# A change to a kernel

A Trainium2 kernel in raw Bass. Each change is traced through the code before it is run; then its result is given, and at the end why.

## The inputs

From the reference program:

~~~python
D_MODEL = 1024
BATCH = 1
SEQ = 512
DEPTH = 2
RW_HEADS = 8
RW_HEAD_DIM = 64
RW_WIDTH = RW_HEADS * RW_HEAD_DIM
RW_DECAY_RANK = 64
RW_ICLR_RANK = 64
RW_GATE_RANK = 128
RW_COLS = 3 * RW_WIDTH + RW_DECAY_RANK + RW_ICLR_RANK + RW_GATE_RANK
RW_GN_EPS = 64e-5
RET_HEADS = 4
RET_QK_DIM = 64
RET_V_DIM = 128
RET_QK_WIDTH = RET_HEADS * RET_QK_DIM
RET_V_WIDTH = RET_HEADS * RET_V_DIM
RET_COLS = 2 * RET_QK_WIDTH + 2 * RET_V_WIDTH
RET_CHUNK = 128
ROPE_BASE = 10000.0
SG_GROUPS = 4
SG_CHUNK = 128
SG_WIDTH = 512
SG_GROUP_DIM = SG_WIDTH // SG_GROUPS
SG_COLS = 2 * SG_WIDTH
N_BRANCH = 3
BRANCH_WIDTH = 512
GATE_COLS = N_BRANCH * D_MODEL
IN_COLS = RW_COLS + RET_COLS + SG_COLS + GATE_COLS
D_FF = 2816
CONV_WIDTH = 3
EPS = 1e-6
N_HEADS = 4
HEAD_DIM = 64
BR_WIDTH = N_HEADS * HEAD_DIM
N_BRANCH_2 = 5
N_MEM = 256
ROPE_THETA = 10000.0
Q_BLOCK = 128
DSA_TOPK_MAX = 256
IDX_HEADS = 4
IDX_DIM = 32
KV_LATENT = 128
NSA_KV_DIM = 64
CMP_LEN = 32
CMP_STRIDE = 16
def setup_inputs(seed=0):
    out = dict(first_inputs(seed))
    for name, value in second_inputs(seed + 1).items():
        if name != "x":
            out[name + "_2"] = value
    return out
def setup_inputs(seed=0):
    import zlib
    import numpy as np
    out = dict(_drawn_inputs(seed))
    spreads = {}
    factors = {'rw_w_up': 8.0,
     'rw_a0': 4.8,
     'rw_k_k': 4.971,
     'rw_k_a': 4.233,
     'rw_lnx_g': 4.426,
     'rw_lnx_b': 8.0,
     'sg_ln_g': 5.07,
     'sg_ln_b': 8.0,
     'ffn_conv_b': 3.88,
     'norm_g_2': 3.821,
     'kv_norm_2': 8.0,
     'nsa_pe_k_2': 8.0,
     'nsa_pe_v_2': 3.962,
     'nsa_wc1_k_2': 2.726,
     'nsa_wc2_k_2': 2.73,
     'mem_norm_2': 8.0,
     'final_norm_2': 2.788}
    for name, (base, spread) in spreads.items():
        noise = np.random.default_rng([zlib.crc32(name.encode()), seed]).standard_normal(out[name].shape)
        drawn = base * np.exp(spread * noise) if base else spread * noise
        out[name] = jnp.asarray(drawn.astype(out[name].dtype))
    for name, factor in factors.items():
        out[name] = (out[name] * factor).astype(out[name].dtype)
    return out
~~~

## The kernel

This version passes the check below. Parts that the changes do not touch are left out, as marked.

~~~python
from contextlib import ExitStack, contextmanager
import numpy as np
import concourse.bass as bass
import concourse.mybir as mybir
F32 = mybir.dt.float32
F32R = mybir.dt.float32r
I32 = mybir.dt.int32
ALU = mybir.AluOpType
ACT = mybir.ActivationFunctionType
AX = mybir.AxisListType
P = 128
T = 512
# ... lines 13 to 16 left out
NCH = T // CH
# ... lines 18 to 28 left out
    at, out = 0, {}
# ... lines 30 to 93 left out
class Own:
    def __init__(self, engine, sem):
        self.engine, self.sem, self.n = engine, sem, 0
# ... lines 97 to 101 left out
    def tell(self, sem):
        self.settle()
        self.engine.sem_inc(sem, 1)
# ... lines 105 to 112 left out
    sems = {name: stack.enter_context(nc.semaphore(f"{name}_{side}")) for name in names if not (landed and name in LANDED)}
# ... lines 114 to 122 left out
def slot(core, s, width):
    return core.slots[:, s * width:(s + 1) * width]
def load_ahead(sp, sems, core, split, unit, blocks, landed):
    sp.wait_ge(sems["split"], split)
    for n in range(RING):
        sp.dma_start(slot(core, n, blocks * P), unit(n)).then_inc(landed[n], 16)
def stream(sp, sems, core, unit, count, blocks=KD, ring=RING, freed="split", ahead=False):
# ... lines 130 to 142 left out
def high_part(act, sems, core, s, half):
    width = s[1]
    act.copy(core.wh[:, half, 0:width], slot(core, s[0], s[1])[:, 0:width]).then_inc(sems["rounded"], 1)
def low_part(dve, sems, core, s, half):
    width = s[1]
    dve.tensor_tensor(core.wl[:, half, 0:width], slot(core, s[0], s[1])[:, 0:width],
                      core.wh[:, half, 0:width].bitcast(F32), ALU.subtract).then_inc(sems["split"], 1)
# ... lines 150 to 156 left out
def first_high(act, sems, core, raw, tile=0):
    act.copy(core.wh[:, tile, 0:FIRST * P], raw[:, 0:FIRST * P]).then_inc(sems["first_rounded"], 1)
def other_high(act, sems, core, raw, tile=0):
    act.copy(core.wh[:, tile, FIRST * P:KD * P], raw[:, FIRST * P:KD * P]).then_inc(sems["rounded"], 1)
def first_low(dve, sems, core, raw, tile=0):
    dve.wait_ge(sems["first_rounded"], 1)
    at = slice(0, FIRST * P)
    dve.tensor_tensor(core.wl[:, tile, at], raw[:, at], core.wh[:, tile, at].bitcast(F32), ALU.subtract).then_inc(sems["first_split"], 1)
def other_low(dve, sems, core, raw, tile=0):
    dve.wait_ge(sems["rounded"], tile + 1)
    at = slice(FIRST * P, KD * P)
    dve.tensor_tensor(core.wl[:, tile, at], raw[:, at], core.wh[:, tile, at].bitcast(F32), ALU.subtract).then_inc(sems["split"], 1)
def await_first(pe, sems, k, tile=0):
# ... lines 170 to 172 left out
        pe.wait_ge(sems["split"], tile + 1)
# ... lines 174 to 184 left out
        .then_inc(sems["split"], 1)
# ... lines 186 to 195 left out
        pe.wait_ge(sems["split"], n + 1)
# ... lines 197 to 199 left out
def three_passes(pe, bank, core, half, h_ready=None, firsts=None, first=0):
# ... lines 201 to 205 left out
        mm = block_passes(pe, bank, core, half, k, core.hh[:, k, :], core.hl[:, k, :], k == 0, k == KD - 1)
# ... lines 207 to 211 left out
def project(pe, sems, core, count, h_ready=None, first=0):
    def tile(s, split, evacuated, h_ready=None):
        if h_ready is None:
            pe.wait_ge(sems["split"], split)
# ... lines 216 to 259 left out
def spread_root(pe, sems, core, first=0, bank=7):
    for c in range(NCH):
        mm = pe.matmul(core.banks[bank][:, c * CH:(c + 1) * CH], core.by_token[:, first + c:first + c + 1].to_broadcast([P, P]),
                       core.eye[:, :], start=True, stop=True)
    mm.then_inc(sems["spread"], 1)
OPENING = ["spread", "root_ready", "u_rounded", "u_split", *FIRSTS]
def opening_round(act, sems, core, gain, high, first=0):
# ... lines 267 to 286 left out
def start_loads(sp, sems, core, start, unit):
    def x(n):
        sp.dma_start(core.x[:, 2 * n:2 * n + 2, :], start.x[:, 2 * n:2 * n + 2, :]).then_inc(sems[f"x{n}"], 16)
    def weights(n):
        sp.dma_start(slot(core, n, KD * P), unit(n)).then_inc(sems[LANDED[n]], 16)
# ... lines 292 to 347 left out
def opening_split(dve, sems, core, gain, high, low, first=0):
    if first:
        dve.sem_inc(sems["split"], 1)
# ... lines 351 to 362 left out
def norm_scale(dve, sems, own, x, root, gain, out, tiles=KD):
# ... lines 364 to 407 left out
def rwkv(nc, core, layer, b, units, loads, y, landed, first_gates, first, start=None):
    par, small, con, banks = core.par, core.small, core.con, core.banks
# ... lines 410 to 457 left out
        at = CONST1[name] + l * RCH
# ... lines 459 to 468 left out
    with phase(nc, *LANDED, "projected", "evacuated", "scaled", "mixed", "rounded", "split", *NORM, *OPENING, "params", "x_spilled",
# ... lines 470 to 472 left out
               "own", "own_act", *(START if start is not None else ()), landed=landed) as (block, sems):
        @block.sync
        def _(sp):
# ... lines 476 to 493 left out
                sp.wait_ge(sems["split"], s - RING + 1)
                load(s)
                spill(s - 6)
            sp.wait_ge(sems["split"], count - 2)
# ... lines 498 to 508 left out
        def _(pe):
# ... lines 510 to 517 left out
                    pe.wait_ge(sems["split"], s + 1)
# ... lines 519 to 544 left out
            def lora_product(j):
                lo, m = 64 * (j % 2), j // 2
# ... lines 547 to 652 left out
                        pe.wait_ge(sems["y_out"], 2 * c)
# ... lines 654 to 716 left out
                    pe.wait_ge(sems["y_out"], 4 * (g - 1))
# ... lines 718 to 747 left out
        def _(act):
# ... lines 749 to 768 left out
            def product(j):
                m = j // 2 if j < 8 else j % 4
                act.wait_ge(sems["prep_mm"], j + 1)
                bank = banks[2 + j % 6][:, :]
# ... lines 773 to 828 left out
                steps(("tail", n))
# ... lines 830 to 860 left out
        def _(pool):
# ... lines 862 to 869 left out
        def _(dve):
            own = Own(dve, sems["own"])
# ... lines 872 to 884 left out
            for s in range(RW_TILES):
                bank = tile_bank(s)[:, :]
# ... lines 887 to 990 left out
                dve.tensor_copy(y[:, 0:2, t], banks[6][:, 0:P].rearrange("p (i n) -> p i n", i=2)).then_inc(sems["y_out"], 1)
                dve.tensor_copy(y[:, 2:4, t], second_kind(banks[6])).then_inc(sems["y_half"], 1)
                dve.wait_ge(sems["y_half"], c + 1)
                dve.tensor_tensor(y[:, 2:4, t], y[:, 2:4, t], second_kind(banks[7]), ALU.add).then_inc(sems["y_out"], 1)
# ... lines 995 to 1038 left out
            dve.wait_ge(sems["y_out"], 2 * NRC)
# ... lines 1040 to 1049 left out
class Extra:
    def __init__(self, unit, first, count, slots, banks, staging, early=(), first_slot=0, kept=None):
        self.unit, self.first, self.count, self.banks, self.staging = unit, first, count, banks, staging
# ... lines 1053 to 1055 left out
    def bank(self, t):
# ... lines 1057 to 1078 left out
def extra_transfers(sp, sems, core, e, begun=False, spilled=0, before_last=None):
# ... lines 1080 to 1085 left out
        sp.wait_ge(sems["split"], t - RING + 1)
# ... lines 1087 to 1095 left out
def extra_products(pe, sems, core, e, name):
    for n in range(e.pe_at, min(e.pe_at + e.blocks[name], KD * e.count)):
        t, k = divmod(n, KD)
        if k == 0:
            pe.wait_ge(sems["split"], t + 1)
            if t >= len(e.banks):
                pe.wait_ge(sems["evacuated"], t - len(e.banks) + 1)
        mm = block_passes(pe, e.bank(t)[:, :], core, t % 2, k, core.hh[:, k, :], core.hl[:, k, :], k == 0, k == KD - 1)
        if k == KD - 1:
            mm.then_inc(sems["projected"], 1)
    e.pe_at += e.blocks[name]
def extra_high(act, sems, core, e, t):
    if t < e.count:
        if t < e.skip:
            act.wait_ge(e.early[t][1], e.early[t][2])
        else:
            act.wait_ge(sems[LANDED[(t - e.skip) % RING]], 16 * (1 + (t - e.skip) // RING))
        if t >= 2:
            act.wait_ge(sems["projected"], t - 1)
        act.copy(core.wh[:, t % 2, 0:KD * P], e.raw(core, t)).then_inc(sems["rounded"], 1)
def extra_evacuations(act, sems, core, e, name):
    while e.act_at < e.done.get(name, 0):
        t = e.act_at
        act.wait_ge(sems["projected"], t + 1)
        if t >= 2 and not e.keeps(t):
            act.wait_ge(sems[SPILLED[t % 2]], 16 * (t // 2))
        act.copy(e.stage(t), e.bank(t)[:, :]).then_inc(sems["evacuated"], 1)
        e.act_at += 1
def extra_highs(act, sems, core, e, name):
    while e.high_at < e.done.get(name, 0):
        extra_high(act, sems, core, e, e.high_at + 2)
        e.high_at += 1
# ... lines 1128 to 1131 left out
            .then_inc(sems["split"], 1)
def extra_lows(dve, sems, core, e, name):
    while e.dve_at < e.done.get(name, 0):
        extra_low(dve, sems, core, e, e.dve_at + 2)
        e.dve_at += 1
def branches(nc, core, b, y_rw, y, y_sg, e, first_gates):
    con, banks, ident, par, small = core.con_b, core.banks, core.ident, core.par, core.small_b
# ... lines 1139 to 1150 left out
    with phase(nc, *EXTRA, "tables", "qk_landed", "v_landed", "sv_landed", "su_landed", "g_landed", "small_landed", "mean_mm",
# ... lines 1152 to 1156 left out
        def _(sp):
# ... lines 1158 to 1181 left out
        def _(pe):
# ... lines 1183 to 1224 left out
            for c in range(NCH):
# ... lines 1226 to 1228 left out
                if c < NCH - 1:
                    for h in range(4):
                        m, lo = h // 2, 64 * (h % 2)
# ... lines 1232 to 1235 left out
                    pe.wait_ge(sems["y_out"], 2 * c)
                for half in range(2):
                    for m in range(2):
                        h, lo = 2 * m + half, 64 * half
# ... lines 1240 to 1275 left out
        def _(act):
# ... lines 1277 to 1316 left out
                    act.copy(y[:, half::2, c * CH:(c + 1) * CH], wide(banks[(1, 7)[half]][:, 0:256], 2)).then_inc(sems["y_out"], 1)
# ... lines 1318 to 1351 left out
        def _(dve):
            own = Own(dve, sems["own"])
            scale = 64 ** -0.5
# ... lines 1355 to 1376 left out
                dve.wait_ge(sems["y_out"], 2 * (c + 1))
# ... lines 1378 to 1400 left out
                    dve.tensor_tensor(wide(b["scores"][:, c, :], 4)[:, h::2, :], wide(banks[2 + 2 * (c % 2) + h][:, 0:256], 2),
                                      wide(table("ret_decay", 512), 4)[:, h::2, :], ALU.mult).then_inc(sems["score_out"], 1)
# ... lines 1403 to 1405 left out
                    extra_lows(dve, sems, core, e, ("scores", 1))
# ... lines 1407 to 1420 left out
            bias = small[:, SMALL1B["sg_b"]:SMALL1B["sg_b"] + 512].rearrange("p (n o i) -> p n o i", n=4, o=1).to_broadcast([P, 4, NCH, P])
# ... lines 1422 to 1448 left out
                    extra_lows(dve, sems, core, e, (("scores", 3), ("y", 1))[c])
# ... lines 1450 to 1468 left out
def merge(nc, core, layer, gates, branch, out_units, ys, highs, lows, blocks, merged, gate, part, following, stored, reload, loads=(), ahead=None, last_stored=None):
    n_br = len(ys)
    kept = stored.shape[2]
    own = n_br - kept
    per = own + 1
    count = KD * per
    banks, x = core.banks, core.x
# ... lines 1476 to 1479 left out
    with nc.sbuf_tensor(f"squares{core.count}", [P, 3, T], F32) as core.squares, \
# ... lines 1481 to 1484 left out
        def width(n):
# ... lines 1486 to 1492 left out
        def _(sp):
# ... lines 1494 to 1511 left out
                sp.wait_ge(sems["split"], n - RING + 1)
# ... lines 1513 to 1523 left out
        def _(pe):
# ... lines 1525 to 1527 left out
                    pe.wait_ge(sems["split"], n + 1)
# ... lines 1529 to 1547 left out
                pe.wait_ge(sems["split"], n + 1)
# ... lines 1549 to 1563 left out
        def _(act):
# ... lines 1565 to 1614 left out
        def _(dve):
# ... lines 1616 to 1619 left out
                                      ALU.subtract).then_inc(sems["split"], 1)
# ... lines 1621 to 1679 left out
def ffn(nc, core, up_units, down_units, conv, high, low, landed, following, loads, rope=None, final=None, ahead=None):
    par, banks, x = core.par, core.banks, core.x
# ... lines 1682 to 1685 left out
    with nc.sbuf_tensor(f"squares{core.count}", [P, 3, T], F32) as core.squares, \
# ... lines 1687 to 1689 left out
        def width(n):
# ... lines 1691 to 1697 left out
        def _(sp):
# ... lines 1699 to 1701 left out
                sp.wait_ge(sems["split"], min(n - RING + 2, count) if n < count + RING else n - RING + 1)
# ... lines 1703 to 1717 left out
        def _(pe):
# ... lines 1719 to 1722 left out
                pe.wait_ge(sems["split"], n + 1)
# ... lines 1724 to 1742 left out
        def _(act):
# ... lines 1744 to 1790 left out
        def _(dve):
            own = Own(dve, sems["own"])
# ... lines 1793 to 1796 left out
                                      ALU.subtract).then_inc(sems["split"], 1)
# ... lines 1798 to 1805 left out
            for n in range(count):
                bank, c = banks[n % 4], conv[:, n % 4, :]
# ... lines 1808 to 1848 left out
def final_norm(nc, core, gain, out):
    with phase(nc, "normed", "stored", "spread") as (block, sems):
        @block.sync
        def _(sp):
# ... lines 1853 to 1857 left out
        def _(dve):
# ... lines 1859 to 1863 left out
        def _(pe):
# ... lines 1865 to 1873 left out
def split_weights(nc, core, blocks=KD, like=None):
    core.count = core.count + 1
# ... lines 1876 to 1878 left out
        core.wh = stack.enter_context(nc.sbuf_tensor(f"weights_high{core.count}", [P, 2, blocks * P], F32R))
        core.wl = stack.enter_context(nc.sbuf_tensor(f"weights_low{core.count}", [P, 2, blocks * P], F32R))
        yield
def block1_layer(nc, core, layer, w, positions, start=None):
    with ExitStack() as outer:
        def buf(stack, name, shape, dt=F32):
            return stack.enter_context(nc.sbuf_tensor(f"{name}{layer}", [P] + shape, dt))
        h_at = next_address(nc)
        core.hh, core.hl = buf(outer, "h_high1", [KD, T], F32R), buf(outer, "h_low1", [KD, T], F32R)
# ... lines 1888 to 1890 left out
        core.con = buf(outer, "con1_sb", [NCONST1])
# ... lines 1892 to 1927 left out
        merged, part = y_rs, y_rw[:, 2:4, :]
        def units(name, count):
            return lambda n: w[name][layer * count + n]
        one, other = core.landed[0:2]
        with split_weights(nc, core, 12), nc.sbuf_tensor(f"y_high1{layer}", [P, 12, T], F32R) as y_high, \
                nc.sbuf_tensor(f"y_low1{layer}", [P, 12, T], F32R) as y_low, nc.sbuf_tensor(f"gate1{layer}", [P, 4, T], F32) as gate, \
                nc.sbuf_tensor(f"stored1{layer}", [P, 2, 1, T], F32) as stored:
# ... lines 1935 to 1940 left out
    with nc.sbuf_tensor(f"h_high2{layer}", [P, KD, T], F32R) as core.hh, nc.sbuf_tensor(f"h_low2{layer}", [P, KD, T], F32R) as core.hl, \
            nc.sbuf_tensor(f"ffn_high{layer}", [P, FFN_TILES, T], F32R) as f_high, nc.sbuf_tensor(f"ffn_low{layer}", [P, FFN_TILES, T], F32R) as f_low, \
            nc.sbuf_tensor(f"conv{layer}", [P, 4, T], F32) as conv, split_weights(nc, core, DOWN):
# ... lines 1944 to 1953 left out
def by_tiles(w, rows):
    L, _, n = w.shape
# ... lines 1956 to 2009 left out
SCALE = 64 ** -0.5
# ... lines 2011 to 2020 left out
    at = np.arange(896)[None, :] - 384
# ... lines 2022 to 2037 left out
        self.whole, self.angle, self.turns = (placed(name, [4, T], dt, 4 * n)[:, :, :] for n, (name, dt) in
                                              enumerate((("whole_turns", I32), ("angles", F32), ("turns", F32))))
# ... lines 2040 to 2113 left out
def final_inverse(dve, sems, core, own):
# ... lines 2115 to 2120 left out
    own.tell(sems["scaled_f"])
# ... lines 2122 to 2133 left out
def project2(nc, core, units, b, p, gain, tmp, u_high, u_low, loads, landed, first_gates, first, last_gain=None):
    con, small, par, banks, tables = b["con"], core.small, core.par, core.banks, b["tables"]
    tl, count = TILES2, IN2_TILES
# ... lines 2137 to 2163 left out
    with phase(nc, *LANDED, "projected", "evacuated", "scaled", "rounded", "split", *NORM, *OPENING, "params", "x_normed", "x_spilled",
# ... lines 2165 to 2177 left out
        def _(sp):
            def spill():
                sp.dma_start(core.x_spill, core.x[:, :, :]).then_inc(sems["x_spilled"], 16)
            def swap(r):
                x, half, _, rows = turning[r]
# ... lines 2183 to 2197 left out
            for n in range(RING, count):
                sp.wait_ge(sems["split"], n - RING + 1)
                sp.dma_start(slot(core, n % RING, KD * P), units(n)).then_inc(sems[LANDED[n % RING]], 16)
                if n == 8:
                    sp.wait_ge(sems["sc_mm"], 1)
                    sp.dma_start(tile("idx_k")[32:64, :], tile("idx_k")[0:32, :]).then_inc(sems["index_copied"], 16)
# ... lines 2204 to 2240 left out
        def _(pe):
# ... lines 2242 to 2246 left out
            def values(name, done):
                for i in range(4):
                    for m in range(2):
                        mm = pe.transpose(banks[6 + i // 2][:, (i % 2) * 256 + m * P:(i % 2) * 256 + (m + 1) * P],
                                          p[:, tl[name] + m, i * P:(i + 1) * P], core.eye[:, :])
                mm.then_inc(sems[done], 1)
            def compressed(j):
                for half in range(2):
                    lo, row = 64 * half, 32 * (j % 4)
# ... lines 2256 to 2259 left out
            def beside(n):
                if n == 2:
                    await_tile(pe, "idx_k")
# ... lines 2263 to 2267 left out
                if n == 8:
# ... lines 2269 to 2271 left out
                    pe.matmul(banks[6][:, :], core.ones[:, :], tmp[:, 2, :], start=True, stop=True).then_inc(sems["ckv_sum"], 1)
                if n in INDEX_AT:
                    i, turn_n = INDEX_AT[n], INDEX_ORDER.index(INDEX_AT[n])
                    if turn_n == 0:
                        pe.wait_ge(sems["turned"], TURNED.index("idx_k") + 1)
# ... lines 2277 to 2280 left out
                    for h in range(4):
                        pe.matmul(banks[rel_banks[h]][:, 0:(i + 1) * P], tile("idx_q")[32 * h:32 * h + 32, i * P:(i + 1) * P],
                                  tile("idx_k")[32 * h:32 * h + 32, 0:(i + 1) * P], start=True, stop=True).then_inc(sems["rel_mm"], 1)
# ... lines 2284 to 2356 left out
            for n in range(count):
# ... lines 2358 to 2361 left out
                if n > first:
                    pe.wait_ge(sems["split"], n + 1)
# ... lines 2364 to 2378 left out
        def _(act):
            own = Own(act, sems["own_act"])
            def beside(n):
# ... lines 2382 to 2393 left out
                if n == 10:
# ... lines 2395 to 2400 left out
                    own.tell(sems["f_exped"])
# ... lines 2402 to 2411 left out
                if n == 17:
# ... lines 2413 to 2417 left out
                    act.mul(turned_f, banks[4][0:NH, :], -1.0 / SCALE).then_inc(sems["f_scaled"], 1)
                if n == 19:
# ... lines 2420 to 2422 left out
                    own.tell(sems["va_out"])
                for at, mm, turned, done in ((21, "fv_mm", "tm_fv", "fv_out"), (23, "sv_mm", "tm_sv", "sv_out")):
                    if n == at:
# ... lines 2426 to 2428 left out
                        own.tell(sems[done])
# ... lines 2430 to 2481 left out
        def _(dve):
# ... lines 2483 to 2515 left out
            def beside(n):
                if n == 4:
# ... lines 2518 to 2520 left out
                    own.tell(sems["f_biased"])
                if n in TURN_AT:
                    r = TURN_AT.index(n)
                    x, _, at, rows = turning[r]
# ... lines 2525 to 2532 left out
                    own.tell(sems["turned"])
                if n == 10:
# ... lines 2535 to 2539 left out
                    own.tell(sems["ckv_normed"])
                if n == 12:
# ... lines 2542 to 2544 left out
                    own.tell(sems["f_logged"])
                if n == 17:
# ... lines 2547 to 2550 left out
                    own.tell(sems["f_summed"])
# ... lines 2552 to 2575 left out
                if n == 26:
# ... lines 2577 to 2585 left out
                    own.tell(sems["placed"])
# ... lines 2587 to 2608 left out
def attention(nc, core, b, pairs, forgotten, e, first_gates):
# ... lines 2610 to 2622 left out
    def width(s):
# ... lines 2624 to 2628 left out
    with phase(nc, *EXTRA, "forgotten", "logit_mm", "masked", "exped", "inverted", "ready", "scaled", "t_mm", "t_out", "pv_mm",
               "y_out", "own", landed=core.landed[1]) as (block, sems):
        @block.sync
        def _(sp):
# ... lines 2633 to 2640 left out
        def _(pe):
            def logits(s):
                if not has(s):
                    return
                part, i = pair(s), steps[s][1]
                if s >= 2:
                    pe.wait_ge(sems["masked"], s - 1)
                w = width(s)
                for h in range(2):
                    mm = pe.matmul(banks[2 * (s % 2) + h][:, 0:w], part["q"][half(h), i * P:(i + 1) * P], part["k"][half(h), 0:w],
                                   start=True, stop=True)
                mm.then_inc(sems["logit_mm"], 1)
# ... lines 2653 to 2663 left out
            def values(s):
                if not has(s):
                    return
                part, i = pair(s), steps[s][1]
                pe.wait_ge(sems["t_out"], 2 * s + 2)
                done = sum(f < s for f in finished)
                if part["first"] and done:
                    pe.wait_ge(sems["y_out"], done)
                last = blocks(s)[-1]
                for rows, at in blocks(s):
                    for h in range(2):
                        mm = pe.matmul(banks[6][half(h), i * P:(i + 1) * P], part["values"](h, at // P), turned[0:rows, s % 2, h, at:at + P],
                                       start=(part["first"] and at == 0), stop=(part["last"] and (rows, at) == last))
                mm.then_inc(sems["pv_mm"], 1)
            for d in around:
                transposes(2 * d)
                extra_products(pe, sems, core, e, ("between", d))
                transposes(2 * d + 1)
                extra_products(pe, sems, core, e, ("turned", d))
# ... lines 2683 to 2686 left out
                extra_products(pe, sems, core, e, ("last", d))
        @block.scalar
        def _(act):
# ... lines 2690 to 2697 left out
            def evacuate(s):
                if not has(s):
                    return
                if s >= 2:
                    act.wait_ge(sems["pv_mm"], s - 1)
# ... lines 2703 to 2707 left out
            def scale(s):
# ... lines 2709 to 2712 left out
                act.mul(l, l, stats[:, s % 4, 5:6]).then_inc(sems["scaled"], 1)
            extra_high(act, sems, core, e, 0)
            extra_high(act, sems, core, e, 1)
            for d in around:
                extra_evacuations(act, sems, core, e, ("last", d - 1))
# ... lines 2718 to 2721 left out
                extra_highs(act, sems, core, e, ("last", d - 1))
                scale(2 * d + 2)
                scale(2 * d + 3)
            extra_evacuations(act, sems, core, e, ("last", around[-1]))
        @block.vector
        def _(dve):
            own = Own(dve, sems["own"])
            def mask(s):
# ... lines 2730 to 2736 left out
                w = width(s)
# ... lines 2738 to 2743 left out
                for h in range(2):
                    own(dve.tensor_tensor_reduce(out=probs[s % 4][:, h, 0:w], in0=banks[2 * (s % 2) + h][:, 0:w],
                                                 in1=pair(s)["mask"](h, steps[s][1]), scale=1.0, scalar=NEG * 1e-5, op0=ALU.add,
                                                 op1=ALU.max, accum_out=stats[:, s % 4, h:h + 1]))
                own.settle()
                dve.tensor_scalar(stats[:, s % 4, 2:4], stats[:, s % 4, 0:2], -SCALE, None, ALU.mult).then_inc(sems["masked"], 1)
            def normalise(s):
# ... lines 2751 to 2753 left out
                sums = stats[:, s % 4, 4:6]
                own(dve.tensor_scalar(sums, sums, 1e-30, None, ALU.max))
                own.settle()
                own(dve.reciprocal(sums, sums))
                own.settle()
                if pair(s)["row"] is not None:
                    own(dve.tensor_tensor(sums, sums, pair(s)["row"](steps[s][1]), ALU.mult))
                own.tell(sems["inverted"])
                l = probs[s % 4][:, 0, 0:width(s)]
                dve.tensor_scalar(l, l, stats[:, s % 4, 4:5], None, ALU.mult).then_inc(sems["ready"], 1)
            def output(s):
                if has(s) and s in finished:
                    dve.wait_ge(sems["pv_mm"], s + 1)
                    dve.tensor_tensor(pair(s)["out"], banks[6][:, :], pair(s)["z"], ALU.mult).then_inc(sems["y_out"], 1)
            extra_low(dve, sems, core, e, 0)
            for d in around:
                output(2 * d - 1)
# ... lines 2771 to 2773 left out
                    extra_low(dve, sems, core, e, 1)
                normalise(2 * d + 2)
                normalise(2 * d + 3)
                extra_lows(dve, sems, core, e, ("last", d - 1))
            dve.wait_ge(sems["y_out"], len(finished))
def stick_breaking(nc, core, b, p, e, following):
    con, banks = b["con"], core.banks
# ... lines 2781 to 2794 stand in the diff
            def load_following(t):
                sp.dma_start(following.raw(core, t), following.unit(following.first + t)).then_inc(core.landed[1][t], 16)
            def others():
                for t in range(1, RING):
                    sp.wait_ge(sems["split"], e.skip + t)
                    load_following(t)
            for t in range(e.skip, e.count):
                extra_load(sp, sems, core, e, t)
            load_following(0)
# ... lines 2804 to 2919 stand in the diff
    for d in range(-2, steps // 2 + 1):
        n = BESIDE_LATER[d - 12] if 12 <= d < steps // 2 else 0
        between, turned, last = (0, 0, 4) if d < 0 else (2, 3, 3) if d < 12 else (n // 2, n - n // 2, 0)
        slots += [(("between", d), between), (("turned", d), turned), (("last", d), last)]
    return slots
class TwoBuffers:
    def __init__(self, queries, others):
        self.queries, self.others = queries, others
    def __getitem__(self, at):
        rows, tiles, tokens = at
        if isinstance(tiles, slice):
# ... lines 2931 to 2934 left out
def block2_layer(nc, core, layer, w, con, tables):
    with ExitStack() as outer:
        def buf(stack, name, shape, dt=F32, rows=P):
            return stack.enter_context(nc.sbuf_tensor(f"{name}{layer}", [rows] + shape, dt))
        tl = TILES2
# ... lines 2940 to 2944 left out
        extra_high = nc.alloc_sbuf_tensor_at(f"extra_high{layer}", [P, 2, KD * P], F32R,
# ... lines 2946 to 2951 left out
        b["tm_fv"], b["tm_sv"] = (p[:, tl[n]:tl[n] + 2, :].rearrange("p a (c n) -> p (a c) n", c=2) for n in ("fox_v", "sb_v"))
        b["tm_kv"], b["tm_s"] = wide(p[:, tl["vs_vw"], :], 4), buf(inner, "tm_s", [4, N_SCALARS])
# ... lines 2954 to 2959 left out
        def stored_gate(t):
            return gates(t // N_STORED * N_BR2 + N_BR2 - N_STORED + t % N_STORED)
        with split_weights(nc, core, like=h_at), nc.sbuf_tensor(f"norm_tmp3{layer}", [P, 4, T], F32) as tmp:
# ... lines 2963 to 2969 left out
                return scored[:, start:start + (i + 1) * P]
            b["score"] = score
            project2(nc, core, lambda n: w["in2"][layer * IN2_TILES + n], b, p,
                     core.par[:, PAR2["norm"]:PAR2["norm"] + KD] if layer else core.both_gains[:, :], tmp, u_high, u_low,
                     loads, core.landed[0], stored_gate, 1 if layer else 0, None if layer else core.gains[:, 0:KD])
        x_flat = core.x[:, :, :].rearrange("p a t -> p (a t)")
        beside_stick = 5
# ... lines 2977 to 2996 stand in the diff
                b["probs"] = [buf(scratch, f"probs{n}", [2, T]) for n in range(4)]
                b["probsT"] = core.ring[:, 6 * T:10 * T].rearrange("p (a h t) -> p a h t", a=2, h=2)
                def causal(i):
                    at = CONST2["causal"] + 384 - i * P
                    return con[:, at:at + (i + 1) * P]
                def grow(i):
                    return (i + 1) * P
                def pair(name, m, k, values, mask, keys=grow, diagonal=None, row=None, first=True, last=True):
                    return {"q": p[:, tl[name + "_q"] + m, :], "k": k, "values": values, "mask": mask, "keys": keys,
                            "diagonal": diagonal, "row": row, "first": first, "last": last,
                            "out": p[:, tl[name + "_q"] + m, :], "z": p[:, tl[name + "_z"] + m, :]}
                forgotten = [p[:, tl[n], :] for n in ("ckv", "idx_q")] + [b["cum"][:, n, :] for n in range(2)]
                pairs = []
                for m in range(2):
# ... lines 3011 to 3015 left out
                    pairs.append(pair("nsa", m, p[:, tl["ks"], :], lambda h, j: b["tm_kv"][:, j, 0:64], lambda h, i: causal(i),
                                      row=gate(1), first=False, last=False))
                    pairs.append(pair("nsa", m, p[:, tl["kw"], :], lambda h, j: b["tm_kv"][:, j, 64:128], lambda h, i: causal(i),
                                      row=gate(2), first=False))
                def head(values, m):
                    return lambda h, j: values[:, j, (2 * m + h) * 64:(2 * m + h + 1) * 64]
                for m in range(2):
                    pairs.append(pair("fox", m, p[:, tl["fox_k"] + m, :], head(b["tm_fv"], m),
# ... lines 3024 to 3031 left out
                core.slots = core.ring
# ... lines 3033 to 3038 left out
        with split_weights(nc, core, 2 * N_BR2), nc.sbuf_tensor(f"y_high2{layer}", [P, 10, T], F32R) as y_high, \
                nc.sbuf_tensor(f"y_low2{layer}", [P, 10, T], F32R) as y_low, nc.sbuf_tensor(f"part2{layer}", [P, 2, T], F32) as part, \
                nc.sbuf_tensor(f"stored2{layer}", [P, 2, N_STORED, T], F32) as stored:
            ys, highs, lows = ([a[:, 2 * n:2 * n + 2, :] for n in range(N_BR2)] for a in (queries, y_high, y_low))
            merge(nc, core, layer, gates, lambda d: w["branch2"][layer * KD + d], lambda d: w["out2"][layer * KD + d], ys, highs, lows, 2,
                  merged, gate, part, following, stored, ((core.x[:, :, :], core.x_spill),), loads, None if following is None else
# ... lines 3045 to 3079 left out
def program(nc, w, positions, out):
# ... lines 3081 to 3087 left out
    with ExitStack() as stack:
        def buf(ctx, name, shape):
            return ctx.enter_context(nc.sbuf_tensor(name, [P] + shape, F32))
# ... lines 3091 to 3093 left out
        core.landed = [[stack.enter_context(nc.semaphore(f"{side}_{name}")) for name in LANDED] for side in ("one", "other", "third")]
# ... lines 3095 to 3141 left out
~~~

## The check

Each version is built for the chip and then run in the instruction-level simulator with its race detector on. The run must end, and the outputs must be finite and agree with the reference within bounds. A version can fail by a data race, a semaphore race, a deadlock, NaN or inf, wrong values, a read of memory that it has not written, or a refusal by the build. The simulator fills memory that was never written with NaN and refuses most reads of bytes that still belong to an earlier tile.

## Change 1, to the kernel above

~~~diff
--- before.py
+++ after.py
@@ -2781,14 +2781,18 @@
     tl = TILES2
     width = [T - j * P for j in range(4)]
     at = [sum(width[:j]) for j in range(5)]
-    zs, soft = b["z"], b["soft"]
     suffix, strict01, strict_neg = (con[:, CONST2[n]:CONST2[n] + P] for n in ("suffix", "strict01", "strict_neg"))
-    def span(buf, h, j):
-        return buf[:, h % 2, at[j]:at[j + 1]]
     cum, tails = [(4, 0), (5, 0), (6, 0), (6, 256)], b["tails"]
-    def z_bank(j):
-        at = 384 if j == 3 else 0
-        return banks[(0, 1, 2, 1)[j]][:, at:at + width[j]]
+    def zs(h):
+        return b["z"][h]
+    def soft(h):
+        return b["soft"][h % 3]
+    def part(buf, j):
+        return buf[:, at[j]:at[j + 1]]
+    def z_bank(h, j):
+        start = 384 if j == 3 else 0
+        return banks[((0, 2, 0, 2), (1, 7, 1, 7))[h % 2][j]][:, start:start + width[j]]
+    made = {(h, j): n + 1 for n, (j, h) in enumerate([(j, h) for j in (0, 1, 3, 2) for h in range(2)])}
     with phase(nc, *EXTRA, "z_mm", "z_out", "logged", "soft", "tails", "cum_mm", "less", "weights", "pv_mm", "y_out", "own", "own_act") as (block, sems):
         @block.sync
         def _(sp):
@@ -2804,116 +2808,156 @@
             extra_transfers(sp, sems, core, e, begun=True, before_last=others)
         @block.tensor
         def _(pe):
-            def logits(h):
-                m, lo = h // 2, 64 * (h % 2)
-                q, k = p[lo:lo + 64, tl["sb_q"] + m, :], p[lo:lo + 64, tl["sb_k"] + m, :]
-                for j in range(4):
-                    if h and j == 0:
-                        pe.wait_ge(sems["z_out"], 4 * h)
-                    if j == 3:
-                        extra_products(pe, sems, core, e, ("first", h - 1))
-                        pe.wait_ge(sems["z_out"], 4 * h + 2)
-                    pe.matmul(z_bank(j), k[:, j * P:(j + 1) * P], q[:, j * P:], start=True, stop=True)\
-                        .then_inc(sems["z_mm"], 1)
-            logits(0)
-            extra_products(pe, sems, core, e, "lead")
-            for h in range(4):
-                m, lo = h // 2, 64 * (h % 2)
-                if h < 3:
-                    logits(h + 1)
+            def logits(m, js):
+                for j in js:
+                    for h in (2 * m, 2 * m + 1):
+                        lo = 64 * (h % 2)
+                        q, k = p[lo:lo + 64, tl["sb_q"] + m, :], p[lo:lo + 64, tl["sb_k"] + m, :]
+                        pe.matmul(z_bank(h, j), k[:, j * P:(j + 1) * P], q[:, j * P:], start=True, stop=True)\
+                            .then_inc(sems["z_mm"], 1)
+            def sums(h):
                 pe.wait_ge(sems["soft"], h + 1)
                 if h:
                     pe.wait_ge(sems["less"], h)
                 for j in range(4):
                     bank, c = cum[j]
-                    pe.matmul(banks[bank][:, c:c + width[j]], suffix, span(soft, h, j), start=True, stop=(j == 3))
+                    pe.matmul(banks[bank][:, c:c + width[j]], suffix, part(soft(h), j), start=True, stop=(j == 3))
                     if j == 2:
-                        pe.matmul(banks[bank][:, c + P:c + 2 * P], core.ones[:, :], span(soft, h, 3), start=False, stop=True)
+                        pe.matmul(banks[bank][:, c + P:c + 2 * P], core.ones[:, :], part(soft(h), 3), start=False, stop=True)
                 pe.wait_ge(sems["tails"], h + 1)
                 for j in (1, 0):
                     bank, c = cum[j]
-                    tail = (tails[:, P:3 * P], tails[:, 0:P])[j]
-                    pe.matmul(banks[bank][:, c + P:c + 2 * P], core.ones[:, :], span(soft, h, j + 1)[:, 0:P], start=False, stop=False)
+                    tail = (tails[h % 2][:, P:3 * P], tails[h % 2][:, 0:P])[j]
+                    pe.matmul(banks[bank][:, c + P:c + 2 * P], core.ones[:, :], part(soft(h), j + 1)[:, 0:P], start=False, stop=False)
                     mm = pe.matmul(banks[bank][:, c + 2 * P:c + width[j]], core.ones[:, :], tail, start=False, stop=True)
                 mm.then_inc(sems["cum_mm"], 1)
-                extra_products(pe, sems, core, e, h)
-                if h:
-                    pe.wait_ge(sems["y_out"], h)
-                pe.wait_ge(sems["weights"], h + 1)
+            def values(m):
+                pe.wait_ge(sems["weights"], 2 * m + 2)
                 for j in range(4):
-                    mm = pe.matmul(banks[7][lo:lo + 64, j * P:], b["tm_sv"][:, j, h * 64:(h + 1) * 64],
-                                   span(zs, h, j), start=(j == 0), stop=(j == 3))
+                    for h in (2 * m, 2 * m + 1):
+                        lo = 64 * (h % 2)
+                        mm = pe.matmul(banks[7][lo:lo + 64, j * P:], b["tm_sv"][:, j, h * 64:(h + 1) * 64],
+                                       part(zs(h), j), start=(j == 0), stop=(j == 3))
                 mm.then_inc(sems["pv_mm"], 1)
+            logits(0, (0, 1, 3))
+            extra_products(pe, sems, core, e, "lead")
+            pe.wait_ge(sems["z_out"], 4)
+            logits(0, (2,))
+            extra_products(pe, sems, core, e, "gap")
+            pe.wait_ge(sems["z_out"], 8)
+            logits(1, (0, 1, 3))
+            sums(0)
+            extra_products(pe, sems, core, e, "sums0")
+            pe.wait_ge(sems["z_out"], 12)
+            logits(1, (2,))
+            sums(1)
+            extra_products(pe, sems, core, e, "sums1")
+            pe.wait_ge(sems["z_out"], 14)
+            values(0)
+            extra_products(pe, sems, core, e, "values")
+            sums(2)
+            extra_products(pe, sems, core, e, "sums2")
+            sums(3)
+            extra_products(pe, sems, core, e, "sums3")
+            pe.wait_ge(sems["y_out"], 1)
+            values(1)
         @block.scalar
         def _(act):
             own = Own(act, sems["own_act"])
-            def whole(buf, h):
-                return buf[:, h % 2, 0:at[4]]
+            def scores(h, js):
+                for j in js:
+                    act.wait_ge(sems["z_mm"], 8 * (h // 2) + made[h % 2, 3 if j == 1 else j])
+                    own(act.mul(part(zs(h), j), z_bank(h, j), SCALE))
+                    own(act.activation(part(soft(h), j), z_bank(h, j), ACT.Abs, scale=SCALE))
+                    own.tell(sems["z_out"])
             def logarithm(h):
-                if h >= 2:
-                    act.wait_ge(sems["pv_mm"], h - 1)
-                for j in range(4):
-                    act.wait_ge(sems["z_mm"], 4 * h + j + 1)
-                    own(act.mul(span(zs, h, j), z_bank(j), SCALE))
-                    own(act.activation(span(soft, h, j), z_bank(j), ACT.Abs, scale=SCALE))
-                    own.tell(sems["z_out"])
-                if h == 0:
-                    extra_high(act, sems, core, e, 1)
-                own(act.activation(whole(soft, h), whole(soft, h), ACT.Exp, scale=-1.0))
+                own(act.activation(soft(h)[:, :], soft(h)[:, :], ACT.Exp, scale=-1.0))
                 own.settle()
-                act.activation(whole(soft, h), whole(soft, h), ACT.Ln, bias=core.ones[:, 0:1]).then_inc(sems["logged"], 1)
+                act.activation(soft(h)[:, :], soft(h)[:, :], ACT.Ln, bias=core.ones[:, 0:1]).then_inc(sems["logged"], 1)
+            def weights(h):
+                act.wait_ge(sems["less"], h + 1)
+                act.activation(zs(h)[:, :], zs(h)[:, :], ACT.Exp).then_inc(sems["weights"], 1)
             extra_high(act, sems, core, e, 0)
             act.preload_act_table_set(LOG_AND_EXP)
+            scores(0, (0, 1, 3))
+            extra_high(act, sems, core, e, 1)
+            act.wait_ge(sems["split"], 1)
+            scores(1, (0, 1, 3))
+            extra_evacuations(act, sems, core, e, "lead")
+            scores(0, (2,))
             logarithm(0)
-            for h in range(4):
-                extra_evacuations(act, sems, core, e, h - 1 if h else "lead")
-                if h < 3:
-                    logarithm(h + 1)
-                extra_highs(act, sems, core, e, h - 1 if h else "lead")
-                act.wait_ge(sems["less"], h + 1)
-                act.activation(whole(zs, h), whole(zs, h), ACT.Exp).then_inc(sems["weights"], 1)
-            extra_evacuations(act, sems, core, e, 3)
+            scores(1, (2,))
+            logarithm(1)
+            extra_highs(act, sems, core, e, "lead")
+            extra_evacuations(act, sems, core, e, "gap")
+            act.wait_ge(sems["split"], 2)
+            scores(2, (0, 1, 3))
+            act.wait_ge(sems["cum_mm"], 1)
+            scores(3, (0, 1, 3))
+            extra_highs(act, sems, core, e, "gap")
+            weights(0)
+            scores(2, (2,))
+            logarithm(2)
+            scores(3, (2,))
+            weights(1)
+            extra_evacuations(act, sems, core, e, "sums1")
+            logarithm(3)
+            extra_highs(act, sems, core, e, "sums1")
+            weights(2)
+            extra_evacuations(act, sems, core, e, "sums2")
+            weights(3)
+            extra_evacuations(act, sems, core, e, "sums3")
         @block.vector
         def _(dve):
             own = Own(dve, sems["own"])
             def softplus(h):
                 dve.wait_ge(sems["logged"], h + 1)
-                a = slice(0, at[4])
-                own(dve.scalar_tensor_tensor(out=soft[:, h % 2, a], in0=zs[:, h % 2, a], scalar=0.0, in1=soft[:, h % 2, a],
+                own(dve.scalar_tensor_tensor(out=soft(h)[:, :], in0=zs(h)[:, :], scalar=0.0, in1=soft(h)[:, :],
                                              op0=ALU.max, op1=ALU.add))
                 own.settle()
                 for j in range(4):
-                    d = span(soft, h, j)[:, 0:P]
+                    d = part(soft(h), j)[:, 0:P]
                     own(dve.tensor_tensor(d, d, strict01, ALU.mult))
                 own.tell(sems["soft"])
-                two, three = span(soft, h, 2), span(soft, h, 3)
-                own(dve.tensor_tensor(tails[:, 0:P], two[:, P:2 * P], three, ALU.add))
-                own(dve.tensor_tensor(tails[:, P:2 * P], span(soft, h, 1)[:, P:2 * P], two[:, 0:P], ALU.add))
+                if h >= 2:
+                    dve.wait_ge(sems["cum_mm"], h - 1)
+                tail, one, two, three = tails[h % 2], *(part(soft(h), j) for j in (1, 2, 3))
+                own(dve.tensor_tensor(tail[:, 0:P], two[:, P:2 * P], three, ALU.add))
+                own(dve.tensor_tensor(tail[:, P:2 * P], one[:, P:2 * P], two[:, 0:P], ALU.add))
                 own.settle()
-                own(dve.tensor_tensor(tails[:, 2 * P:3 * P], span(soft, h, 1)[:, 2 * P:3 * P], tails[:, 0:P], ALU.add))
+                own(dve.tensor_tensor(tail[:, 2 * P:3 * P], one[:, 2 * P:3 * P], tail[:, 0:P], ALU.add))
                 own.tell(sems["tails"])
                 for j in range(4):
-                    d = span(zs, h, j)[:, 0:P]
+                    d = part(zs(h), j)[:, 0:P]
                     own(dve.tensor_tensor(d, d, strict_neg, ALU.add))
                 own.settle()
+            def less(h):
+                dve.wait_ge(sems["cum_mm"], h + 1)
+                for j in range(4):
+                    bank, c = cum[j]
+                    own(dve.scalar_tensor_tensor(out=part(zs(h), j), in0=banks[bank][:, c:c + width[j]], scalar=-1.0,
+                                                 in1=part(zs(h), j), op0=ALU.mult, op1=ALU.add))
+                own.tell(sems["less"])
+            def output(m):
+                dve.wait_ge(sems["pv_mm"], m + 1)
+                dve.tensor_tensor(p[:, tl["sb_q"] + m, :], banks[7][:, :], p[:, tl["sb_z"] + m, :], ALU.mult)\
+                    .then_inc(sems["y_out"], 1)
             extra_low(dve, sems, core, e, 0)
             extra_low(dve, sems, core, e, 1)
             softplus(0)
-            for h in range(4):
-                dve.wait_ge(sems["cum_mm"], h + 1)
-                for j in range(4):
-                    bank, c = cum[j]
-                    own(dve.scalar_tensor_tensor(out=span(zs, h, j), in0=banks[bank][:, c:c + width[j]], scalar=-1.0,
-                                                 in1=span(zs, h, j), op0=ALU.mult, op1=ALU.add))
-                own.tell(sems["less"])
-                if h < 3:
-                    softplus(h + 1)
-                extra_lows(dve, sems, core, e, h - 1 if h else "lead")
-                dve.wait_ge(sems["pv_mm"], h + 1)
-                m, lo = h // 2, 64 * (h % 2)
-                dve.tensor_tensor(p[lo:lo + 64, tl["sb_q"] + m, :], banks[7][lo:lo + 64, :], p[lo:lo + 64, tl["sb_z"] + m, :],
-                                  ALU.mult).then_inc(sems["y_out"], 1)
-            dve.wait_ge(sems["y_out"], 4)
+            softplus(1)
+            extra_lows(dve, sems, core, e, "lead")
+            less(0)
+            extra_lows(dve, sems, core, e, "gap")
+            less(1)
+            softplus(2)
+            softplus(3)
+            output(0)
+            extra_lows(dve, sems, core, e, "sums1")
+            less(2)
+            less(3)
+            output(1)
+            dve.wait_ge(sems["y_out"], 2)
 BESIDE_LATER = (2, 6, 4, 4, 4, 4, 4, 4, 6, 2, 6, 2)
 def beside_attention(steps):
     slots = []
@@ -2977,20 +3021,21 @@
         with ExitStack() as stack:
             b["cum"], b["stats"] = buf(stack, "cum", [2, T]), buf(stack, "stats", [4, 6])
             with ExitStack() as scratch:
-                b["z"] = core.ring[:, 0:2560].rearrange("p (h n) -> p h n", h=2)
-                b["soft"] = core.ring[:, 2560:5120].rearrange("p (h n) -> p h n", h=2)
+                columns = 10 * P
+                b["soft"] = [core.ring[:, (2 + n) * columns:(3 + n) * columns] for n in range(3)]
                 core.slots = x_flat
                 core.wh = extra_high
                 with ExitStack() as own:
-                    b["tails"] = buf(own, "tails", [3 * P])
+                    b["tails"] = [buf(own, "tails", [3 * P])[:, :], p[:, tl["idx_k"], 0:3 * P]]
                     aligned(nc, own, f"stick_pad{layer}", h_at)
                     core.wl = buf(own, "stick_low", [2, KD * P], F32R)
+                    b["z"] = [core.ring[:, n * columns:(n + 1) * columns] for n in range(2)]
+                    b["z"] += [buf(own, f"more_z{n}_", [columns])[:, :] for n in range(2)]
                     attention_gates = Extra(
                         stored_gate, beside_stick, KD * N_STORED - beside_stick, beside_attention(4 * PAIRS2),
                         core.banks[7:8], [core.ring[:, 5 * T - P:6 * T - P], p[:, tl["kc_vc"], :]], first_slot=RING - 1)
                     stick_breaking(nc, core, b, p, Extra(
-                        stored_gate, 0, beside_stick, [(("first", -1), 2), ("lead", 6), *((slot, n) for h in range(4) for slot, n in (
-                            (("first", h), 2 if h < 3 else 0), (h, 6 if h < 3 else 8)))],
+                        stored_gate, 0, beside_stick, [("lead", 8), ("gap", 8), ("sums0", 4), ("sums1", 4), ("values", 4), ("sums2", 4), ("sums3", 8)],
                         core.banks[3:4], [p[:, tl[n], :] for n in ("ckv", "kc_vc")],
                         [(early_stick(core, t), core.early_stick[t], 16 * (layer + 1)) for t in range(2)]), attention_gates)
                 core.wl = extra_low
~~~

### Trace

1. The hunks, in order.
 - Setup of `stick_breaking`: `zs(h)`, `soft(h)` and `part(buf, j)` replace `span`. z now has four buffers, soft three, tails two. `z_bank(h, j)` uses banks 0 and 2 for even heads, 1 and 7 for odd. `made` numbers the `z_mm` increments.
 - Tensor block: logits go by pair m, `sums(h)` fills banks 4 to 6, `values(m)` fills bank 7, and extra products use bank 3 under new slot names.
 - Scalar block: `scores`, `logarithm` and `weights` in a new sequence, with waits on `split` and `cum_mm`.
 - Vector block: `softplus`, `less` and `output`, with `y_out` now counted per pair.
 - `block2_layer`: soft in ring columns 2560 to 6400, z[0:2] in ring columns 0 to 2560, z[2:4] as two new buffers, second tail in `p[:, tl["idx_k"], 0:3 * P]`, and a new `Extra` list.

2. Numbers: `width` = 512, 384, 256, 128 and `at` = 0, 512, 896, 1152, 1280. `made` gives (0,0)=1, (1,0)=2, (0,1)=3, (1,1)=4, (0,3)=5, (1,3)=6, (0,2)=7, (1,2)=8. PE issues logits(0,(0,1,3)) as 1 to 6 and logits(0,(2,)) as 7, 8; pair 1 gives 9 to 14, then 15, 16. The counts match.

3. Can ACT read a z bank while PE writes it? Even j=1 and j=3 share bank 2. `made[h % 2, 3 if j == 1 else j]` makes j=1 wait for 5 (even) or 6 (odd), the last write to that bank. ACT tells `z_out` as h0: 1, 2, 3; h1: 4, 5, 6; then 7 and 8. PE rewrites banks 0 and 1 after `wait_ge(sems["z_out"], 4)`, which covers both j=0 reads. It starts pair 1 after 8, so all four banks are free. Pair 1: h2 tells 9 to 11 and h3 tells 12 to 14. The wait for 12 covers banks 0 and 1 again.

4. Bank 7 also receives `values`. `wait_ge(sems["z_out"], 14)` is the tell after head 3's j=3 read, the last z read from bank 7 (j=2 of head 3 is in bank 1). `values(1)` waits for `y_out` 1, after the DVE read of bank 7.

5. Row tiles: heads of a pair contract 64 rows at 0 or 64. Even and odd heads write different banks, so two row tiles never meet in one bank. In `values` K is 128 and outputs lie on partitions 0–63 and 64–127. The Trainium skill's PSUM page makes zero regions per bank and quadrant, so the two interleaved groups with `start=(j == 0)` leave each other's bits alone.

6. Reuse of soft: only `soft(3)` returns to buffer 0. Its readers are head 0's `sums` and DVE tail adds. The adds precede `tails`, on which `sums(0)` waits; `cum_mm` 1 follows the last matmul. `act.wait_ge(sems["cum_mm"], 1)` stands before `scores(3, ...)`, so this reuse is ordered.

7. Reuse of tails: head 2 takes tail 0 after `cum_mm` 1, head 3 takes tail 1 after `cum_mm` 2 (`h - 1`). Banks 4 to 6 are refilled after `less` h. These waits name the right reader each time.

8. z buffers: each head has its own. ACT settles through `tell` before `logged`; DVE settles the `strict_neg` adds before `less`; `weights` waits for `less`; `values(m)` waits for `weights` 2m+2. ACT's FIFO queue makes that count cover both heads. All 1280 columns of soft and z are written by the four parts before a whole-buffer access.

9. Extra tiles: 8+8+4+4+4+4+8 = 40 = 5 tiles of 8 blocks. Tiles finish at lead, gap, sums1, sums2, sums3. ACT evacuates at exactly those names; highs and lows at lead, gap, sums1 produce tiles 2, 3, 4. With one bank, tile t needs `evacuated` t.

10. Does any wait cycle exist? First trip: PE lead needs `split` 1 from high(0) and low(0). ACT does scores(0), high(1), `split` 1, scores(1), evacuates tile 0. PE passes 4, issues j=2, and gap needs `split` 2 and `evacuated` 1, both available. ACT logs heads 0 and 1, does high(2), evacuates tile 1, then scores(2). PE has passed 8. DVE finishes softplus 0 and 1, so `sums(0)` runs and releases scores(3).

11. Middle: sums0 needs `split` 3 and `evacuated` 2, done. ACT tells 12, PE issues j=2 and runs `sums(1)` (less 1). ACT does high(3), weights(0), scores(2,(2,)), logarithm(2), scores(3,(2,)), weights(1). DVE does low(3) before less(1); its `rounded` 4 came before weights(0). The sums1 slot ends tile 2; ACT evacuates it once the spill of tile 0 lands. values(0) needs weights 2, which do not depend on later PE work.

12. Last: `sums(2)` needs softplus(2) (logged 3). ACT runs logarithm(3), then high(4) on `projected` 3. DVE runs softplus(3), output(0), low(4), less(2). PE sums2 ends tile 3, `sums(3)` needs less 3; ACT runs weights(2), evacuates tile 3, weights(3). sums3 needs `split` 5 and `evacuated` 4, then values(1). No cycle. SP's `others` waits for `split` 3, 4, 5, all reached; its place inside `extra_transfers` is left out.

13. Output: `output(m)` writes all partitions of `sb_q + m` after `pv_mm`; pair m's logits were earlier on PE, where matmuls complete in order. The final wait is 2, matching two increments.

14. Storage: are the early raw tiles under the new soft buffers? `early_stick` is left out. The waits on `split` 1 before `scores(1` and `split` 2 before `scores(2` come after the DVE subtract of each raw tile; ACT's own raw reads could still be in flight only if `rounded` had not fired, and the low waits for it. That would fit tiles under soft(1) and soft(2), and those waits would close it.

15. Does `core.ring` reach column 6400? Its definition is left out. Visible uses reach 5120; the 12-block weights with x-sized slots suggest at least 6144, which proves neither side. The two new z buffers add 10240 bytes inside `own`, in a scope that precedes 16 KiB of `probs` allocations in the same `scratch`; the total cannot be formed.

16. `idx_k`: the printed users are in `project2`, a finished phase. The printed attention operands use ckv, idx_q, ks, kw and others, not idx_k. It is written by the tail adds before PE reads it. Operands stay legal: DVE has at most one PSUM input, and PE reads SBUF.

17. Weighing: every printed ordering closes, values keep the same formula, and no cycle appears. The riskiest new access is soft(3) over soft(0), closed by `act.wait_ge(sems["cum_mm"], 1)`. The remaining doubt is space: the ring's end and the 10 KiB of growth, which a build would refuse. The forecast is a pass.

Verdict before the run: it passes the check (chance of passing: 77 in 100).

### Result

The version passed the check. It also gave the right result on a Trainium2 chip.

## Why change 1 passed

A near version failed with a data race:

~~~text
PsumBankConflict: PSUM bank conflict (core 0): Activation READ(banks1) and the earlier PE WRITE(banks1) both use PSUM bank 2, partitions 0-31, and nothing orders them: the earlier instruction is PE instruction #11478 and engine Activation is only synchronized with PE instructions through #11476.
Prior Instruction I-18649 :  PE Matmult out=[dt.float32@banks1_set+384:[[1024, 128], [1, 128]]] in=[dt.float32@queries0_set+2432:[[6144, 64], [1, 128]], dt.float32@others0_set+384:[[11776, 64], [1, 128]]] start_tensor_calc=True stop_tensor_calc=True tile_size=(64, 128) tile_position=(0, 0)  update:S[z_mm_b]++1
[cut]
~~~

From that version to this one:

~~~diff
--- before.py
+++ after.py
@@ -2867,5 +2867,5 @@
             def scores(h, js):
                 for j in js:
-                    act.wait_ge(sems["z_mm"], 8 * (h // 2) + made[h % 2, j])
+                    act.wait_ge(sems["z_mm"], 8 * (h // 2) + made[h % 2, 3 if j == 1 else j])
                     own(act.mul(part(zs(h), j), z_bank(h, j), SCALE))
                     own(act.activation(part(soft(h), j), z_bank(h, j), ACT.Abs, scale=SCALE))
~~~

The tightest place is each pair's shared PSUM bank. `z_bank` puts j=1 and j=3 together: bank 2 for even heads, bank 7 for odd.

PE issues (0, 1, 3) in one run, so j=3 is written while ACT may be reading j=1. `made` numbers even j=1 as 3 and even j=3 as 5. `made[h % 2, 3 if j == 1 else j]` makes the j=1 read wait for 5 (even) or 6 (odd), the last write to that bank before the j=2 matmuls, which use banks 0 and 1.

The near version waited with `made[h % 2, j]`, that is 3. Its message fits exactly: ACT reads PSUM bank 2 and is synchronised through #11476, while the unordered write is #11478, two matmuls later. Its 128 columns at `+384` and its 64 rows at `tile_position=(0, 0)` are even-head j=3.

The columns are disjoint, but the Trainium skill's PSUM page states that two engines on one bank and quadrant collide whatever the columns. The rule thus comes from that page and the message. On a chip the near version was not run.

Later reuse of the z banks 0, 1, 2 and 7 is held by the `z_out` waits 4, 8, 12 and 14, and by the `y_out` wait for the second `values` in bank 7; 4 and 12 guard banks 0 and 1.

The trace in hindsight. The forecast was right. Step 3 decided it: it named the shared bank, the counts 5 and 6, and the line that makes j=1 wait for j=3; the near version's #11476 and #11478 confirm the distance of two. Step 17 ranked soft(3) over soft(0) as riskiest instead, but its closing wait does hold.

Recounting gives 40 blocks as 5 tiles, 10240 bytes for the two z buffers and `z_out` values up to 14 as stated.

Step 12's `split` 3, 4, 5 rests on unprinted `RING` and `e.skip`; step 14 rests on the unprinted `early_stick`; step 15's 6144 is a guess. The pass settles that the space fits and that the run ends without a reported race, not the values guessed.

To carry over. When PSUM tiles are repacked so that two matmul outputs share a bank and quadrant, and PE issues both without waiting for the first reader in between, check that this reader waits for the last of these writes, not merely for its own output, even where the columns are disjoint.
